# A change to a kernel

A Trainium2 kernel in raw Bass. Each change is traced through the code before it is run; then its result is given, and at the end why.

## The inputs

From the reference program:

~~~python
D_MODEL = 1024
BATCH = 1
SEQ = 512
DEPTH = 2
GRID_W = 64
CTX_LEN = 256
HEAD_DIM = 64
N_Q_HEADS = 8
N_KV_HEADS = 2
GQA_GROUP = N_Q_HEADS // N_KV_HEADS
ATTN_WIDTH = N_Q_HEADS * HEAD_DIM
KV_WIDTH = N_KV_HEADS * HEAD_DIM
CONV_GROUPS = 4
CONV_WIDTH = CONV_GROUPS * 64
CONV_K = 3
FOURIER_GROUPS = 4
FOURIER_GROUP_DIM = 64
FOURIER_WIDTH = FOURIER_GROUPS * FOURIER_GROUP_DIM
N_BRANCHES = 3
D_FF = 4 * D_MODEL
Q_BLOCK = 128
ROPE_THETA = 10000.0
ROPE_HALF = HEAD_DIM // 2
EPS = 1e-6
N_MOD = 6
OFF_B = 0
OFF_C = OFF_B + CONV_WIDTH
OFF_X = OFF_C + CONV_WIDTH
OFF_F = OFF_X + CONV_WIDTH
OFF_Q = OFF_F + FOURIER_WIDTH
OFF_K = OFF_Q + ATTN_WIDTH
OFF_V = OFF_K + KV_WIDTH
OFF_G = OFF_V + KV_WIDTH
IN_WIDTH = OFF_G + N_BRANCHES * D_MODEL
N_EVEN = (DEPTH + 1) // 2
N_ODD = DEPTH // 2
CONF_WIDTH = D_MODEL // 2
CONF_KERNEL = 31
LRU_WIDTH = D_MODEL // 2
LRU_HEADS = 8
LRU_HEAD_DIM = LRU_WIDTH // LRU_HEADS
LRU_CONV = 4
LRU_C = 8.0
AB_OUT = CONF_WIDTH + LRU_WIDTH
def setup_inputs(seed=0):
    out = dict(first_inputs(seed))
    for name, value in second_inputs(seed + 1).items():
        if name != "x":
            out[name + "_2"] = value
    return out
def setup_inputs(seed=0):
    import zlib
    import numpy as np
    out = dict(_drawn_inputs(seed))
    spreads = {}
    factors = {'ctx': 2.874,
     'g_q': 8.0,
     'g_k': 8.0,
     'conf_ln_b_2': 3.896,
     'lru_b_a_2': 22.341,
     'lru_b_x_2': 8.0}
    for name, (base, spread) in spreads.items():
        noise = np.random.default_rng([zlib.crc32(name.encode()), seed]).standard_normal(out[name].shape)
        drawn = base * np.exp(spread * noise) if base else spread * noise
        out[name] = __import__('jax').numpy.asarray(drawn.astype(out[name].dtype))
    for name, factor in factors.items():
        out[name] = (out[name] * factor).astype(out[name].dtype)
    return out
~~~

## The kernel

This version passes the check below. Parts that the changes do not touch are left out, as marked.

~~~python
# ... lines 1 to 3 stand in the diff
from concourse import mybir
F32 = mybir.dt.float32
F32R = mybir.dt.float32r
ALU = mybir.AluOpType
ACT = mybir.ActivationFunctionType
AX_X = mybir.AxisListType.X
P = 128
D = 1024
KB = D // P
SEQ = 512
# ... lines 14 to 21 left out
R = 4
TILE = KB * P
# ... lines 24 to 28 left out
FIRST = 2 * KB
FIRST_IN_RING = {10: 0, 11: 1, 12: 2, 13: 3}
HALF_GROUPS = {(0, "ctx"): (0, 8, 16), (0, "main"): (1, 0, 0), (1, "main"): (1, 0, 0)}
MOD_STEPS = tuple((i, k, s) for i in range(N_MOD) for k in range(KB) for s in range(2 if i < 2 else 1))
MOD_AT = tuple(u for u in range(60) for _ in range(2 if u % 16 == 4 else 1))
MOD_BUFFERS = 3
assert len(MOD_STEPS) == len(MOD_AT)
def mod_last(i, k):
    return max(n for n, (a, b, _) in enumerate(MOD_STEPS) if (a, b) == (i, k))
SHIFT = 96
FRONT = (Z_F, Z_F + 1, Z_K, Z_Q, "dft", Z_Q + 1, "mix", Z_Q + 2, Z_Q + 3,
         Z_C, Z_X, Z_B, Z_C + 1, Z_X + 1, Z_B + 1, Z_K + 1)
HEAD_BLOCKS = (Z_K, Z_Q, Z_Q + 1, Z_Q + 2, Z_Q + 3)
M_ORDER = (6, 7, 0, 1, 2, 3, 4, 5)
# ... lines 43 to 55 stand in the diff
    of, g0, n = HALF_GROUPS[layer, stream]
    out = []
    for i in range(16):
        out.append(("gate", i))
        for g in range(g0 + n * i // 16, g0 + n * (i + 1) // 16):
            out += [("mod", 2 * g), ("mod", 2 * g + 1)]
        if i % 4 == 3:
            out.append(("branch", i // 4))
# ... lines 64 to 79 left out
VCOL, N_VCOL = vector_columns()
def plan():
    steps, at = [], 0
    def add(kind, n, layer=0, stream="main"):
        nonlocal at
        steps.append((kind, layer, stream, at))
        at += n
# ... lines 87 to 98 left out
    add("mod", FIRST)
    add("norm1", 0, 0, "ctx")
    block(0, "ctx")
    block(0, "main")
# ... lines 103 to 109 stand in the diff
    add("ffn", FFN_TILES, 0)
    add("post_ffn", 0, 0)
    add("ml_in", 10)
# ... lines 113 to 118 left out
    return steps, at
def stream_tiles(w):
    out = []
    def cols(m, first, n):
        part = m[:, first:first + n * P].reshape(KB, P, n, P)
# ... lines 124 to 132 left out
    def mix(length):
# ... lines 134 to 140 left out
        for i in range(0, rows.shape[1], TILE):
            t = np.zeros((P, TILE), np.float32)
            part = rows[:, i:i + TILE]
            t[:, :part.shape[1]] = part
            out.append(t)
    def fill(layer, stream):
        w_in, of = w["w_in"][layer], HALF_GROUPS[layer, stream][0]
        for kind, i in fill_tiles(layer, stream):
            if kind == "gate":
                cols(w_in, 14 * P + i % 2 * D + M_ORDER[i // 2] * P, 1)
            elif kind == "mod":
                part = w["w_mod"][of][i % 2 * 512:(i % 2 + 1) * 512, i // 2 * 256:(i // 2 + 1) * 256]
# ... lines 153 to 164 left out
    def ffn(gate, up, down):
        for first, n in FFN_GROUPS:
# ... lines 167 to 169 left out
            for m in range(KB):
                t = np.zeros((P, TILE), np.float32)
                part = down[first * P:(first + n) * P, m * P:(m + 1) * P]
                t[:, :n * P] = part.reshape(n, P, P).transpose(1, 0, 2).reshape(P, n * P)
                out.append(t)
    for kind, layer, stream, at in plan()[0]:
# ... lines 176 to 192 left out
        elif kind == "merge":
            cols(w["w_in"][layer], 14 * P + 2 * D, 8)
            for m in range(0, KB, 2):
                both = [w["w_attn_out"][layer][:, n * P:(n + 1) * P] for n in (m, m + 1)]
                out.append(np.concatenate(both).reshape(KB, P, P).transpose(1, 0, 2).reshape(P, TILE))
# ... lines 198 to 203 left out
        elif kind == "ab":
            m = w["ab_w_in_2"][0]
            cols(m, 12 * P, 4)
            for b in range(4):
                if b == 2:
                    out.append(lru_gates())
                cols(m, b * P, 1)
# ... lines 211 to 222 stand in the diff
            ffn(w["ffn_w_gate_2"][layer], w["ffn_w_up_2"][layer], w["ffn_w_down_2"][layer])
        elif kind == "ml_in":
            t = np.zeros((D, P), np.float32)
# ... lines 226 to 239 left out
    return np.ascontiguousarray(np.stack(out), dtype=np.float32)
# ... lines 241 to 291 left out
    def now(self, sem, more=0):
        n = self.n.get(id(sem), 0) + more
        if self.i is not None and id(sem) in self.per:
# ... lines 295 to 297 left out
    def next(self, sem, n=1):
        self.n[id(sem)] = self.n.get(id(sem), 0) + n
        return self.now(sem)
# ... lines 301 to 309 left out
def build(nc, ws, vecs, mats, ropes, x_in, ctx_in, bv_in, out, upto=None):
    steps, n_tiles = plan()
    if upto is not None:
        n_tiles = steps[upto][3]
        steps = steps[:upto]
    with ExitStack() as stack:
        def sb(name, shape, dt=F32):
            return stack.enter_context(nc.sbuf_tensor(name, shape, dt))
        def sem(name):
            return stack.enter_context(nc.semaphore(name))
        raw = sb("raw", [P, R, TILE])
# ... lines 321 to 326 left out
        y_hi = sb("y_hi", [P, KB, SEQ], F32R)
        y_lo = sb("y_lo", [P, KB, SEQ], F32R)
        z = sb("z", [P, 16, SEQ])
        kv = sb("kv", [P, 12, SEQ], F32R)
# ... lines 331 to 356 left out
        bank = [banks[:, i, :] for i in range(4)]
        ring = stack.enter_context(nc.psum_tensor("ring", [P, R, SEQ], F32))
        ones, ident, head_ones, causal = (mat[:, i * P:(i + 1) * P] for i in range(4))
        kvf = kv[:, :, :].rearrange("p a b -> p (a b)")
        nk = SEQ + CTX
        k_pair = kvf[:, 0:2 * nk].rearrange("p (g k) -> p g k", g=2)
        k_one = kvf[:, 2 * nk:4 * nk].rearrange("p (g k) -> p g k", g=2)
# ... lines 364 to 371 stand in the diff
        thr_row, den_row = xv[one_row, 2, :], xv[one_row, 3, :]
        def v_parts(y, h):
# ... lines 374 to 380 left out
        loaded = [sem(f"loaded{i}") for i in range(R)]
# ... lines 382 to 386 left out
        w_hi_ready = sem("w_hi_ready")
        w_ready = sem("w_ready")
        tile_done = sem("tile_done")
# ... lines 390 to 398 left out
        dve_own = sem("vector_own")
# ... lines 400 to 430 left out
        s_gread = sem("lru_gates_read")
        s_rec = sem("recurrent_input_ready")
# ... lines 433 to 440 stand in the diff
        s_one_less = sem("one_less_square_ready")
        s_drive = sem("drive_root_ready")
# ... lines 443 to 482 left out
        s_first_in = [sem(f"first_mod_weights_loaded{t}") for t in range(FIRST)]
# ... lines 484 to 621 left out
        def square_at(k, first, last=None):
            return scr[:, 2 if k == first else 3 if k == last else k % 2, :]
# ... lines 624 to 628 left out
            return z[:, b:b + 2, :].rearrange("p a b -> p (a b)")
        def mod_sums(i, late=0):
            at0 = 16 * late
# ... lines 632 to 637 stand in the diff
            turns = n // size
            turn[0] = None
            if first + turns * size + LEAD > n_tiles:
# ... lines 641 to 658 left out
        def _(sp):
            sp.dma_start(vec[:, :], vecs).then_inc(s_vec, 16)
            for t in range(FIRST):
                if t in FIRST_IN_RING:
                    sp.wait_ge(s_first, FIRST_IN_RING[t] + 1)
                sp.dma_start(first_tile(t), ws[t]).then_inc(s_first_in[t], 16)
                if t == R - 1:
                    sp.dma_start(mat[:, :], mats).then_inc(s_mat, 16)
                if t == 2 * R - 1:
                    sp.dma_start(xc[:, :, :], ctx_in.rearrange("(k p) t -> p k t", p=P)).then_inc(s_ctx, 16)
                    sp.dma_start(bias_rows, bv_in.rearrange("o (h p) -> (o h) p", p=P)).then_inc(s_bv, 16)
            for u, t in enumerate(FIRST_IN_RING):
                sp.wait_ge(s_first, t + 1)
                sp.dma_start(raw[:, u, :], ws[FIRST + u]).then_inc(loaded[u], 16)
            sp.dma_start(x[:, :, :], x_in.rearrange("(k p) t -> p k t", p=P)).then_inc(s_in, 16)
            def load(t, at_index, after):
                sp.wait_ge(w_ready, after)
                sp.dma_start(raw[:, t % R, :], at_index).then_inc(loaded[t % R], 16)
            def loads(a, b):
                with sp.Fori(0, (b - a) // R, 1) as i:
                    for u in range(R):
                        sp.wait_ge(w_ready, i * R + (a + u - R + 1))
                        sp.dma_start(raw[:, u, :], ws[bass.ds(i * R + (a + u), 1)].rearrange("o p n -> (o p) n"))\
                            .then_inc(loaded[u], 16)
            def mod_load(tile):
# ... lines 684 to 689 stand in the diff
            for t in range(mid, end):
                load(t, ws[t], t - R + 1)
                for tile in range(N_MOD * KB):
                    before = MOD_AT[mod_last(*divmod(tile - MOD_BUFFERS, KB))] if tile >= MOD_BUFFERS else -LEAD - R
# ... lines 694 to 700 stand in the diff
                sp.wait_ge(s_x, 3 * KB + k + 1)
                sp.dma_start(out[k * P:(k + 1) * P, :], x[:, k, :]).then_inc(s_out, 16)
            sp.wait_ge(s_out, 16 * KB)
        @block.scalar
        def _(act):
            C = Counts()
# ... lines 707 to 712 stand in the diff
                nc.scalar.activation(w_hi[:, t % R, :], raw[:, t % R, :], ACT.Copy).then_inc(w_hi_ready, 1)
            def done(c, off=0):
                act.wait_ge(tile_done, off + (c + 1 + R))
# ... lines 716 to 728 left out
            def upper(n, src, dst, bias=None, then=None):
                for k in range(n):
# ... lines 731 to 733 left out
                    if bias is None:
                        nc.scalar.activation(dst(k), src(k), ACT.Copy).then_inc(hi_ready, 1)
# ... lines 736 to 760 left out
            def col(name, i, off):
                at0 = VCOL[name][0] + i
                return vec[:, at0:at0 + 1] if isinstance(off, int) else vec[:, bass.ds(off + at0, 1)]
            def ab(first):
                def tile(n, o, func, bias, scale=1.0):
                    c = first + n
                    split(c)
                    done(c)
                    nc.scalar.activation(o, ring[:, c % R, :], func, bias=bias, scale=scale).then_inc(post, 1)
                def recurrent_upper(b):
                    act.wait_ge(s_rec, b + 1)
                    nc.scalar.activation(y_hi[:, 4 + b, :], xv[:, b, :], ACT.Copy).then_inc(s_rec_hi, 1)
                def value(n, b):
# ... lines 774 to 782 stand in the diff
                        if b < 3:
                            act.wait_ge(s_gate, b + 1)
                        else:
                            done(c)
# ... lines 787 to 792 left out
                    act.sem_inc(post, 1)
# ... lines 794 to 814 left out
                def lru_upper(b):
                    act.wait_ge(s_lru, b + 1)
                    nc.scalar.activation(y_hi[:, 4 + b, :], xv[:, b, :], ACT.Copy).then_inc(s_lru_hi, 1)
                def tap_tile(n):
                    split(first + n)
                    act.wait_ge(post, first + n + R)
                    act.sem_inc(post, 1)
# ... lines 822 to 824 left out
                        recurrent_upper(b - 1)
                value(4, 0)
# ... lines 827 to 861 stand in the diff
                nc.scalar.activation(unused_root[:, :], eps[:, 0:1], ACT.Silu)
                for b in range(4):
# ... lines 864 to 867 left out
            def mix_out(layer, first):
                for u in range(KB):
                    c = first + u
                    if layer or u:
                        split(c)
# ... lines 873 to 878 left out
                    nc.scalar.activation(z[:, u, :], ring[:, c % R, :], ACT.Copy).then_inc(evac, 1)
            def residual_parts(i, first, gain):
                begun(first)
                for k in range(KB):
                    act.wait_ge(s_x, C.next(s_x))
                    nc.scalar.activation(h_hi[:, k, :], x[:, k, :], ACT.Copy, scale=v(gain, k)).then_inc(hi_ready, 1)
# ... lines 885 to 887 left out
                for u in range(4):
# ... lines 889 to 891 left out
                    nc.scalar.activation(first_raw(u), ring[:, c % R, :], ACT.Copy).then_inc(post, 1)
                act.wait_ge(ss_ready, C.next(ss_ready))
                column_roots(SEQ)
            def ffn(layer, first):
# ... lines 896 to 899 left out
                nc.scalar.activation(h_rstd, bank[0][:, :], ACT.Copy).then_inc(s_h_rstd, 1)
# ... lines 901 to 914 left out
            def query_key_parts(h, first=0, last=4):
# ... lines 916 to 920 left out
                for o, src, scale in parts[first:last]:
                    nc.scalar.activation(o, src, ACT.Copy, scale=scale).then_inc(s_qk_hi, 1)
# ... lines 923 to 938 left out
            def ml_in(first):
# ... lines 940 to 943 left out
                nc.scalar.activation(h_rstd, bank[0][:, :], ACT.Copy).then_inc(s_h_rstd, 1)
# ... lines 945 to 994 left out
            def step(ins):
                ins.then_inc(act_own, 1)
                act.wait_ge(act_own, C.next(act_own))
            def mlstm(first):
                prod0 = C.now(s_prod)
                def upper_part(n):
# ... lines 1001 to 1005 left out
                    nc.scalar.activation(kv[:, 8 + 2 * (k % 2), j], scr[:, 2 + k % 2, j], ACT.Copy).then_inc(s_prod_hi, 1)
# ... lines 1007 to 1072 left out
                for h in range(N_HEADS):
                    act.wait_ge(s_normed, h + 1)
                    nc.scalar.activation(y_hi[:, h, :], head_out(h), ACT.Copy).then_inc(hi_ready, 1)
# ... lines 1076 to 1092 left out
            def first_mod(first):
                def row(i):
                    act.wait_ge(s_first, KB * (2 - i))
                    nc.scalar.activation(first_rows(i)[:, 0, :], first_row(i, 0), ACT.Copy).then_inc(s_first_rows, 1)
# ... lines 1097 to 1110 left out
            def v_tile(stream, c):
# ... lines 1112 to 1114 left out
                nc.scalar.activation(z[:, 13, :T], bank[2][:, :T], ACT.Copy).then_inc(evac, 1)
            def v_upper(stream):
# ... lines 1117 to 1119 left out
                nc.scalar.activation(v_hi[:, kt:kt + T // P, :, 0:HEAD].rearrange("p k g d -> p (k g) d"),
                                     bank[3][:, :T].rearrange("p (k d) -> p k d", d=HEAD),
                                     ACT.Copy).then_inc(hi_ready, 1)
            def head_tile(layer, stream, c, n, ss0):
# ... lines 1124 to 1130 left out
                nc.scalar.activation(z[:, b, :T], ring[:, c % R, :T], ACT.Copy, scale=g).then_inc(evac, 1)
            def head_roots(n, T, ss0, rot0=None):
# ... lines 1133 to 1137 left out
                nc.scalar.activation(scr[:, 0, :w * HEAD].rearrange("p (g d) -> p g d", d=HEAD),
                                     head_rstd(n, w).rearrange("p (g o) -> p g o", o=1).to_broadcast([P, w, HEAD]),
                                     ACT.Copy).then_inc(s_head_rows, 1)
# ... lines 1141 to 1148 left out
            def front(layer, stream, first):
                T, nf = length(stream), mix_tiles(stream)
                def z_tile(c, block):
                    split(c)
                    done(c)
                    nc.scalar.activation(z[:, block, :T], ring[:, c % R, :T], ACT.Copy).then_inc(evac, 1)
# ... lines 1155 to 1164 left out
                for tt in range(T // P):
                    nc.scalar.activation(y_hi[:, 4 + tt, :], bank[tt][:, :], ACT.Copy).then_inc(hi_ready, 1)
# ... lines 1167 to 1191 left out
            def attention(layer, stream, first):
# ... lines 1193 to 1196 left out
                def fill(i):
                    for t, k in fl.share(i):
# ... lines 1199 to 1212 left out
                        elif kind == "mod" and n % 2:
                            done(c)
                            nc.scalar.activation(fl.rows(n // 2), fl.bank(fl.job[t])[0:4, 0:256],
                                                 ACT.Copy).then_inc(s_gate_read, 1)
                def unnormed(h):
# ... lines 1218 to 1220 left out
                    nc.scalar.activation(z[s, Z_Q + b, :T], ps[0:HEAD, :T], ACT.Copy).then_inc(s_on, 1)
# ... lines 1222 to 1291 left out
            def merge(layer, stream, first):
# ... lines 1293 to 1306 left out
                for j in range(4):
                    split(first + KB + j)
                    for m in (2 * j, 2 * j + 1):
                        act.wait_ge(t_ready, C.next(t_ready))
                        nc.scalar.activation(h_hi[:, m, :T], z[:, m, :T], ACT.Copy, scale=0.5).then_inc(hi_ready, 1)
# ... lines 1312 to 1329 left out
            def kv_norm1(first):
# ... lines 1331 to 1336 left out
                nc.scalar.activation(z[:, CTX_K, :CTX], ring[:, first % R, :CTX], ACT.Copy, scale=v("gk1")).then_inc(evac, 1)
                norm(1, "main", first, 0)
                done(first + 1)
                nc.scalar.activation(z[:, 13, :CTX], ring[:, (first + 1) % R, :CTX], ACT.Copy).then_inc(evac, 1)
# ... lines 1341 to 1345 left out
            act.sem_inc(w_hi_ready, FIRST)
# ... lines 1347 to 1394 left out
        def _(pe):
            C = Counts()
            def three(o, a_hi, a_lo, b_hi, b_lo, start, stop):
                nc.tensor.matmul(o, a_hi, b_hi, start=start, stop=False)
                nc.tensor.matmul(o, a_hi, b_lo, start=False, stop=False)
                return nc.tensor.matmul(o, a_lo, b_hi, start=False, stop=stop)
            def ready(c, off=0):
                pe.wait_ge(w_ready, off + (c + 1))
                pe.wait_ge(post, off + (c + 1))
            def w(c, k, n=P):
                return w_hi[:, c % R, k * n:(k + 1) * n], w_lo[:, c % R, k * n:(k + 1) * n]
            def product(c, T, a_hi, a_lo, blocks=range(KB), o=None, last=True, first_k=0, before=None):
                o = ring[:, c % R, :T] if o is None else o
                for n, k in enumerate(blocks):
                    if before:
                        before(k)
                    m = three(o, *w(c, k), a_hi[:, k, :T], a_lo[:, k, :T], n == 0, n == len(blocks) - 1)
                if last:
                    m.then_inc(tile_done, 1)
            def abreast(c, n, T, k0, off=0):
                for u in range(n):
                    ready(c + u, off)
                for k in range(KB):
                    if k0 is not None:
                        pe.wait_ge(lo_ready, k0 + k + 1)
                    for u in range(n):
                        m = three(ring[:, (c + u) % R, :T], *w(c + u, k), h_hi[:, k, :T], h_lo[:, k, :T], k == 0, k == KB - 1)
                        if k == KB - 1:
                            m.then_inc(tile_done, 1)
# ... lines 1424 to 1543 left out
            def front(layer, stream, first):
# ... lines 1545 to 1566 left out
                m.then_inc(tile_done, 1)
# ... lines 1568 to 1571 left out
                for parity in range(2):
                    at0 = parity * 2 * nkt
# ... lines 1574 to 1583 left out
                    if parity or nf > 1:
                        m.then_inc(tile_done, 1)
# ... lines 1586 to 1609 left out
            def attention(layer, stream, first):
# ... lines 1611 to 1627 left out
                def fill(i):
                    for t, k in fl.share(i):
                        (kind, n), c, job = fl.tiles[t], first + t, fl.job[t]
                        if k == 0:
                            pe.wait_ge(w_ready, c + 1)
# ... lines 1633 to 1652 left out
                        if k == 7:
                            m.then_inc(tile_done, 1)
# ... lines 1655 to 1761 left out
            def merge(stream, first):
# ... lines 1763 to 1770 left out
                for j in range(4):
                    c = first + KB + j
                    ready(c)
                    for i, o in enumerate((ring[:, c % R, :T], bank[j][:, :T])):
                        for k in range(4):
                            m = three(o, *w(c, 4 * i + k), y_hi[:, 4 + k, :T], y_lo[:, 4 + k, :T], k == 0, k == 3)
                        m.then_inc(tile_done if i else s_part, 1)
# ... lines 1778 to 1826 left out
            def ab(first):
                k0 = C.now(lo_ready)
                C.next(lo_ready, KB)
                def tile(n):
                    ready(first + n)
                    product(first + n, SEQ, h_hi, h_lo)
                abreast(first, 3, SEQ, k0)
                for n in range(3, AB_LRU):
                    tile(n)
                pe.wait_ge(s_rec_lo, 4)
                c = first + AB_LRU
                ready(c)
                for b in range(4):
                    if b >= 2:
                        pe.wait_ge(s_gread, 2 * (b - 1))
                    for i in range(2):
# ... lines 1843 to 1862 stand in the diff
                    if b == 3:
                        m.then_inc(s_mean, 1)
                def mixed(n, blocks):
                    c = first + AB_TILES + n
                    for k in blocks:
                        if k < 4:
                            pe.wait_ge(s_conf_lo, k + 1)
                        m = three(ring[:, c % R, :], *w(c, k), y_hi[:, k, :], y_lo[:, k, :], k == 4, k == 3)
                    if k == 3:
                        m.then_inc(tile_done, 1)
# ... lines 1873 to 1924 left out
            def four_abreast(first):
                k0 = C.now(lo_ready)
                C.next(lo_ready, KB)
                def block(u, k):
                    c = first + u
                    m = three(ring[:, c % R, :], *w(c, k), h_hi[:, k, :], h_lo[:, k, :], k == 0, k == KB - 1)
                    if k == KB - 1:
                        m.then_inc(tile_done, 1)
# ... lines 1933 to 1981 left out
            def mlstm(first):
# ... lines 1983 to 1992 left out
                def fill(h, steps):
                    for s in steps:
                        t, k = 2 * h + s // 8, s % 8
                        c, gate = first + t, t % 2 or h == 7
                        if k == 0:
                            pe.wait_ge(w_ready, c + 1)
# ... lines 1999 to 2007 left out
                        if k == 7:
                            m.then_inc(tile_done, 1)
# ... lines 2010 to 2098 left out
                for k in range(KB):
# ... lines 2100 to 2105 left out
                    for u in range(2):
                        m = three(ring[:, (c + u) % R, :], *w(c + u, k), y_hi[:, k, :], y_lo[:, k, :], k == 0, k == KB - 1)
                        if k == KB - 1:
                            m.then_inc(tile_done, 1)
                    if k == 0:
                        total(N_HEADS - 1)
            pe.sem_inc(tile_done, FIRST + R)
# ... lines 2113 to 2153 left out
        def _(dve):
            C = Counts()
            def step(ins, sem=dve_own):
                ins.then_inc(sem, 1)
                dve.wait_ge(sem, C.next(sem))
# ... lines 2159 to 2161 left out
            def posted():
                dve.sem_inc(post, 1)
                C.next(post)
            def done(c, off=0):
                dve.wait_ge(tile_done, off + (c + 1 + R))
            def f(ap):
                return ap.bitcast(F32)
# ... lines 2169 to 2174 stand in the diff
                nc.vector.tensor_tensor(w_lo[:, u, :], raw[:, u, :], f(w_hi[:, u, :]), ALU.subtract).then_inc(w_ready, 1)
            def lower(n, src, dst, hi, bias=None, before=None):
                if before:
                    before(0)
                for k in range(n):
# ... lines 2180 to 2182 left out
                    step(nc.vector.scalar_tensor_tensor(dst(k), src(k), bias(k) if bias else 0.0, f(hi(k)),
                                                   ALU.add, ALU.subtract), lo_ready)
            def both(src, hi, lo):
                step(nc.vector.tensor_copy(hi, src))
                step(nc.vector.tensor_tensor(lo, src, f(hi), ALU.subtract), lo_ready)
# ... lines 2188 to 2206 left out
            def first_shift(k):
                if k == 2:
# ... lines 2209 to 2211 left out
                    dve.sem_inc(s_first_shift, 1)
# ... lines 2213 to 2215 left out
            def normed_parts(T, src, gain_of, shift_of=None, kept=None, shift_made=None):
# ... lines 2217 to 2220 left out
                for k in range(KB + lag):
# ... lines 2222 to 2231 left out
                    if k >= lag:
                        n = k - lag
                        dve.wait_ge(hi_ready, C.next(hi_ready))
                        nc.vector.scalar_tensor_tensor(h_lo[:, n, :T], scr[:, n % 4, :T], shift_of(n) if shift_of else 0.0,
                                                       f(h_hi[:, n, :T]), ALU.add, ALU.subtract).then_inc(lo_ready, 1)
# ... lines 2237 to 2246 left out
            def squares_done():
                dve.sem_inc(s_acc, 1)
# ... lines 2249 to 2264 left out
            def x_add(h):
# ... lines 2266 to 2270 left out
                else:
                    dve.wait_ge(s_x_sq, 1)
                    dve.sem_inc(s_x_added, 1)
# ... lines 2274 to 2328 left out
            def front(layer, stream, first):
# ... lines 2330 to 2384 left out
                dve.sem_inc(s_free, 1)
# ... lines 2386 to 2399 left out
            def query_parts(h, T):
# ... lines 2401 to 2404 left out
                nc.vector.tensor_tensor(y_lo[0:HEAD, slot, :T], z[s, Z_Q + b, :T], f(y_hi[s, slot, :T]),
                                        ALU.subtract).then_inc(s_q, 1)
                C.next(s_q, 2)
            def attention(layer, stream, first):
# ... lines 2409 to 2451 left out
                def parts():
# ... lines 2453 to 2457 left out
                    nc.vector.tensor_tensor(y_lo[:, b, :T], src, f(y_hi[:, b, :T]), ALU.subtract).then_inc(s_p, 1)
# ... lines 2459 to 2471 left out
                for h in range(N_HEADS):
# ... lines 2473 to 2497 left out
                    if h == N_HEADS - 2:
                        dve.sem_inc(post, len(fl.tiles) - R + 1)
# ... lines 2500 to 2512 left out
                dve.sem_inc(post, R - 1 if main else len(fl.tiles))
# ... lines 2514 to 2518 left out
            def merge(stream, first):
# ... lines 2520 to 2540 left out
                dve.sem_inc(s_free, 1)
# ... lines 2542 to 2672 left out
            def ab(first):
                def lower_tile(n):
                    lower_w(first + n)
                def recurrent(b):
                    dve.wait_ge(post, first + b + 1 + R)
                    o = xv[:, b, :]
                    for back in range(4):
# ... lines 2680 to 2682 left out
                        else:
                            ins = nc.vector.scalar_tensor_tensor(o[:, back:], z[:, 8 + b, 0:SEQ - back], w_col,
                                                                 o[:, back:], ALU.mult, ALU.add)
                        if back < 3:
# ... lines 2687 to 2689 left out
                def recurrent_lower(b):
                    dve.wait_ge(s_rec_hi, b + 1)
                    nc.vector.tensor_tensor(y_lo[:, 4 + b, :], xv[:, b, :], f(y_hi[:, 4 + b, :]), ALU.subtract)\
                        .then_inc(s_rec_lo, 1)
                def conv_input(b):
# ... lines 2695 to 2704 stand in the diff
                    for n in range(start, stop):
                        back = DVE_TAPS[n]
                        w_col = v("conf_w", 4 * (CONF_WIDTH - 1 - back) + b)
                        if n == 0:
                            dve.wait_ge(s_ci, b + 1)
                            ins = nc.vector.tensor_scalar(o, z[:, b, :], w_col, v("conf_b", b), ALU.mult, ALU.add)
                        else:
                            dve.wait_ge(dve_own, written[b])
                            ins = nc.vector.scalar_tensor_tensor(o[:, back:], z[:, b, 0:SEQ - back], w_col, o[:, back:],
                                                                 ALU.mult, ALU.add)
                        written[b] = issue(ins)
# ... lines 2716 to 2733 left out
                def lru_out(b):
                    dve.wait_ge(dve_own, written["s", b])
                    nc.vector.tensor_tensor(xv[:, b, :], xv[:, b, :], z[:, 12 + b, :], ALU.mult).then_inc(s_lru, 1)
                def lru_lower(b):
                    dve.wait_ge(s_lru_hi, b + 1)
# ... lines 2739 to 2750 stand in the diff
                    if b:
                        recurrent_lower(b - 1)
# ... lines 2753 to 2790 stand in the diff
                drive(2)
                lru_out(0)
                scan(1)
                lower_tile(18)
                drive(3)
                lru_out(1)
# ... lines 2797 to 2822 stand in the diff
                dve.wait_ge(s_ln_root, 1)
                nc.vector.reciprocal(rstd_cols, root_cols).then_inc(s_ln_rstd, 1)
                dve.wait_ge(s_ln_spread, 1)
                for b in range(5):
# ... lines 2827 to 2830 left out
                    if b:
                        dve.wait_ge(s_conf_hi, b)
                        nc.vector.tensor_tensor(y_lo[:, b - 1, :], z[:, 3 + b, :], f(y_hi[:, b - 1, :]), ALU.subtract)\
                            .then_inc(s_conf_lo, 1)
                C.next(post, AB_TILES)
            def residual_parts(i, first, mixed, gain):
                column_rstd(SEQ, between=lambda: lower_w(first))
                for k in range(KB + 2):
# ... lines 2839 to 2841 left out
                    if 1 <= k <= KB:
                        dve.wait_ge(hi_ready, C.next(hi_ready))
                        nc.vector.scalar_tensor_tensor(h_lo[:, k - 1, :], x[:, k - 1, :], v(gain, k - 1),
                                                       f(h_hi[:, k - 1, :]), ALU.mult, ALU.subtract).then_inc(lo_ready, 1)
# ... lines 2846 to 2979 left out
            def gate_rows_made():
# ... lines 2981 to 2990 left out
                dve.sem_inc(s_row, 1)
            def mlstm(first):
# ... lines 2993 to 3068 left out
                dve.sem_inc(post, 15)
# ... lines 3070 to 3080 left out
            dve.sem_inc(post, FIRST + R)
            C.next(post, FIRST + R)
            dve.sem_inc(w_ready, FIRST)
# ... lines 3084 to 3170 left out
        "ws": stream_tiles(w), "vecs": vector_table(w), "mats": mats, "ropes": ropes,
# ... lines 3172 to 3184 left out
~~~

## The check

Each version is built for the chip and then run in the instruction-level simulator with its race detector on. The run must end, and the outputs must be finite and agree with the reference within bounds. A version can fail by a data race, a semaphore race, a deadlock, NaN or inf, wrong values, a read of memory that it has not written, or a refusal by the build. The simulator fills memory that was never written with NaN and refuses most reads of bytes that still belong to an earlier tile.

## Change 1, to the kernel above

~~~diff
--- before.py
+++ after.py
@@ -1,3 +1,4 @@
+import itertools
 from contextlib import ExitStack
 import numpy as np
 import concourse.bass as bass
@@ -43,13 +44,16 @@
 CONF_WIDTH = 31
 QK_ORDER = (0, 4, 1, 5, 2, 6, 3, 7)
 WARM, WARM_MIXED, WARM_POST = (4, 2, 8), (0, 2, 11), (2, 2, 11)
-PE_TAPS = tuple(range(1, 17))
-DVE_TAPS = (0,) + tuple(range(17, CONF_WIDTH))
+TAP_STEPS = 6
+DVE_TAPS = (0,) + tuple(range(4 * TAP_STEPS + 1, CONF_WIDTH))
 PAD = 16
 FF_SQUARES = 7
 LATE_SUMS = 4
 AB_GATE_TILE = (5, 7, 10, 12)
-AB_LRU, AB_GELU, AB_TAPS, AB_TILES = 8, 13, 17, 25
+AB_LRU, AB_GELU, AB_GAP, AB_TAPS, AB_TILES = 8, 13, 17, 18, 21
+AB_COLUMNS = (12, 14, 17, 19)
+def tap_at(b, j, i):
+    return divmod((4 * b + j) * TAP_STEPS + i, 32)
 def mix_tiles(stream):
     return 2 if stream == "main" else 1
 def fill_tiles(layer, stream):
@@ -103,7 +107,7 @@
     add("kv_norm1", 2, 1, "main")
     block(1, "main")
     add("pre_mix", 0, 0)
-    add("ab", 17 + 2 * 4)
+    add("ab", AB_TILES)
     add("mix_out", 8, 0)
     add("post_mix", 0, 0)
     add("pre_ffn", 0, 0)
@@ -211,12 +215,12 @@
                 cols(m, (4 + b) * P, 1)
             cols(m, 8 * P, 4)
             taps = w["conf_conv_w_2"][0]
-            for b in range(4):
-                for first in PE_TAPS[::8]:
-                    t = np.zeros((P, 8, P), np.float32)
-                    for j in range(8):
-                        t[np.arange(P), j, np.arange(P)] = taps[CONF_WIDTH - 1 - first - j, b * P:(b + 1) * P]
-                    out.append(t.reshape(P, TILE))
+            t = np.zeros((AB_TILES - AB_GAP, P, 32, 32), np.float32)
+            c = np.arange(32)
+            for b, j, i, s in itertools.product(range(4), range(4), range(TAP_STEPS), range(4)):
+                n, g = tap_at(b, j, i)
+                t[1 + n, 32 * s + c, g, c] = taps[CONF_WIDTH - 2 - s - 4 * i, b * P + 32 * j + c]
+            out.extend(t.reshape(-1, P, TILE))
         elif kind == "mix_out":
             cols(w["ml_w_out_2"][0] if layer else w["ab_w_out_2"][0], 0, 8)
         elif kind == "ffn":
@@ -364,8 +368,9 @@
         v_hi = kvf[:, 4 * nk:6 * nk].rearrange("p (k g d) -> p k g d", k=KT_ALL, g=2)
         v_lo = kvf[:, 6 * nk:8 * nk].rearrange("p (k g d) -> p k g d", k=KT_ALL, g=2)
         xv = xc[:, :, :].rearrange("p a b -> p (a b)").rearrange("p (a b) -> p a b", b=SEQ)
-        cin = kvf[:, 0:2 * 4 * (PAD + SEQ)].rearrange("p (a b n) -> p a b n", a=2, b=4)
-        cin_hi, cin_lo = cin[:, 0, :, :], cin[:, 1, :, :]
+        def conv_columns(b):
+            o = kv[:, 4 * b:4 * b + 4, :] if b < 3 else y_hi[:, 0:4, :]
+            return o.bitcast(F32)
         gate_rows = slice(32, 40)
         row = (xv[gate_rows, 2, :], xv[gate_rows, 3, :])
         one_row = slice(0, 1)
@@ -433,8 +438,8 @@
         s_rec_hi = sem("recurrent_input_upper")
         s_rec_lo = sem("recurrent_input_lower")
         s_ci = sem("conv_input_ready")
-        s_ci_hi = sem("conv_input_upper")
-        s_ci_lo = sem("conv_input_lower")
+        s_columns = [sem(f"conv_columns_loaded{b}") for b in range(4)]
+        s_pe_taps = sem("taps_of_tensor_engine_done")
         s_gx = sem("gated_input_ready")
         s_dec = sem("decays_ready")
         s_dec_sq = sem("decays_squared")
@@ -632,6 +637,8 @@
             return bank[2 + i % 2][:, at0:at0 + 2 * KB].rearrange("p (j s) -> p j s", s=2)
         def summed_after(u):
             return [i for i in range(N_MOD) if u == MOD_AT[mod_last(i, KB - 1)] + 2]
+        ab_first = next(at0 for kind, layer, stream, at0 in steps if kind == "ab")
+        raw_tiles = range(ab_first + AB_GAP, ab_first + AB_TILES)
         ff_main = next(at0 for kind, layer, stream, at0 in steps if (kind, layer, stream) == ("ff", 0, "main"))
         turn = [None]
         def grouped(eng, n, first, body, C, per=None, size=R):
@@ -684,6 +691,12 @@
                 if tile >= MOD_BUFFERS:
                     sp.wait_ge(s_mod_read, mod_last(*divmod(tile - MOD_BUFFERS, KB)) + 1)
                 sp.dma_start(mod_weights(tile), ws[n_tiles + tile]).then_inc(s_mod_in[tile % MOD_BUFFERS], 16)
+            def shifted_columns(b):
+                sp.wait_ge(s_ci, b + 1)
+                for s in range(4):
+                    for j in range(4):
+                        sp.dma_start(conv_columns(b)[32 * s:32 * s + 32, j, 1 + s:], z[32 * j:32 * j + 32, b, 0:SEQ - 1 - s])\
+                            .then_inc(s_columns[b], 16)
             mid = -(-ff_main // R) * R
             end = mid + 64
             loads(FIRST + R, mid)
@@ -694,7 +707,21 @@
                     if t == max(mid, ff_main + before + LEAD + R):
                         mod_load(tile)
             last = n_tiles // R * R
-            loads(end, last)
+            ab0 = ab_first // R * R
+            ab1 = -(-(ab_first + AB_TILES + R) // R) * R
+            loads(end, ab0)
+            for t in range(ab0, ab1):
+                n = t - ab_first
+                if n == AB_GAP:
+                    sp.wait_ge(w_ready, t - R + 1)
+                    sp.sem_inc(loaded[t % R], 16)
+                else:
+                    if AB_TAPS <= n - R < AB_TILES:
+                        sp.wait_ge(tile_done, t + 1)
+                    load(t, ws[t], t - R + 1)
+                if n in AB_COLUMNS:
+                    shifted_columns(AB_COLUMNS.index(n))
+            loads(ab1, last)
             for t in range(last, n_tiles):
                 load(t, ws[t], t - R + 1)
             for k in range(KB):
@@ -707,6 +734,10 @@
             def split(c, off=0):
                 t = c + LEAD
                 if isinstance(off, int) and t >= n_tiles:
+                    return
+                if isinstance(off, int) and t in raw_tiles:
+                    act.wait_ge(w_hi_ready, t)
+                    act.sem_inc(w_hi_ready, 1)
                     return
                 act.wait_ge(loaded[t % R], off * (16 // R) + 16 * ((t - FIRST) // R + 1))
                 act.wait_ge(tile_done, off + (t + 1))
@@ -774,9 +805,6 @@
                     tile(n, z[:, b, :], ACT.Identity, half_b[:, b:b + 1], 0.5)
                 def gate(n, b):
                     tile(n, z[:, 4 + b, :], ACT.Tanh, half_b[:, 4 + b:5 + b], 0.5)
-                def conv_input_upper(b):
-                    act.wait_ge(s_ci, b + 1)
-                    nc.scalar.activation(cin_hi[:, b, PAD:], z[:, b, :], ACT.Copy).then_inc(s_ci_hi, 1)
                 def lru_gates(c):
                     split(c)
                     for b in range(4):
@@ -827,35 +855,32 @@
                 recurrent_upper(3)
                 gate(5, 0)
                 value(6, 1)
-                conv_input_upper(0)
                 gate(7, 1)
                 lru_gates(first + AB_LRU)
-                conv_input_upper(1)
                 decays()
                 value(9, 2)
                 powers()
                 gate(10, 2)
                 power_squares()
                 value(11, 3)
-                conv_input_upper(2)
                 gate(12, 3)
                 act.wait_ge(s_one_less, 4)
                 tile(13, z[:, 12, :], ACT.Gelu_apprx_tanh, v("ab_b", 8))
-                conv_input_upper(3)
                 for b in range(1, 4):
                     tile(AB_GELU + b, z[:, 12 + b, :], ACT.Gelu_apprx_tanh, v("ab_b", 8 + b))
                 tap_tile(17)
                 drive_roots()
-                for n in range(18, 22):
-                    tap_tile(n)
-                for b in range(3):
-                    lru_upper(b)
-                    tap_tile(22 + b)
+                tap_tile(18)
+                lru_upper(0)
+                lru_upper(1)
+                lru_upper(2)
+                tap_tile(19)
                 lru_upper(3)
-                split(first + AB_TILES)
+                tap_tile(20)
                 for b in range(4):
                     act.wait_ge(s_cent, b + 1)
                     nc.scalar.activation(scr[:, b, :], z[:, 4 + b, :], ACT.Square).then_inc(s_ln_sq, 1)
+                split(first + AB_TILES)
                 act.wait_ge(s_var, 1)
                 nc.scalar.activation(root_cols, small[:, 8:12], ACT.Sqrt, bias=eps[:, 0:1], scale=1.0 / (4 * P))\
                     .then_inc(s_ln_root, 1)
@@ -1843,20 +1868,23 @@
                         m = three(bank[2 * (b % 2) + i][:, :], *w(c, 4 * i + b), y_hi[:, 4 + b, :], y_lo[:, 4 + b, :],
                                   True, True)
                     m.then_inc(s_gate if b < 3 else tile_done, 1)
-                for n in range(AB_LRU + 1, AB_TAPS):
+                for n in range(AB_LRU + 1, AB_GAP):
                     tile(n)
                 pe.wait_ge(s_gread, 8)
                 for b in range(4):
-                    pe.wait_ge(s_ci_lo, b + 1)
-                    for n, back in enumerate(PE_TAPS):
-                        c, j = first + AB_TAPS + 2 * b + n // 8, n % 8
-                        if j == 0:
-                            ready(c)
-                        s = slice(PAD - back, PAD - back + SEQ)
-                        m = three(bank[b][:, :], *w(c, j), cin_hi[:, b, s], cin_lo[:, b, s], n == 0,
-                                  n == len(PE_TAPS) - 1)
-                        if j == 7:
-                            m.then_inc(tile_done, 1)
+                    pe.wait_ge(s_columns[b], 16 * 16)
+                    if b < 3:
+                        t = first + AB_TAPS + b
+                        pe.wait_ge(loaded[t % R], 16 * ((t - FIRST) // R + 1))
+                    for i in range(TAP_STEPS):
+                        for j in range(4):
+                            n, g = tap_at(b, j, i)
+                            m = nc.tensor.matmul(bank[b][32 * j:32 * j + 32, 4 * i:],
+                                                 raw[:, (first + AB_TAPS + n) % R, 32 * g:32 * g + 32],
+                                                 conv_columns(b)[:, j, 0:SEQ - 4 * i], start=i == 0, stop=i == TAP_STEPS - 1)
+                            if (i, j) == (0, 0) and b != 1:
+                                m.then_inc(tile_done, 1)
+                    m.then_inc(s_pe_taps if b < 3 else tile_done, 1)
                 def mean(b):
                     pe.wait_ge(s_conv, C.next(s_conv))
                     m = nc.tensor.matmul(bank[0][:, :], ones, z[:, 4 + b, :], start=b == 0, stop=b == 3)
@@ -2169,6 +2197,10 @@
             def lower_w(c, off=0):
                 t = c + LEAD
                 if isinstance(off, int) and t >= n_tiles:
+                    return
+                if isinstance(off, int) and t in raw_tiles:
+                    dve.wait_ge(w_ready, t)
+                    dve.sem_inc(w_ready, 1)
                     return
                 u = t % R
                 dve.wait_ge(w_hi_ready, off + (t + 1))
@@ -2695,10 +2727,6 @@
                     dve.wait_ge(post, first + AB_GATE_TILE[b] + 1 + R)
                     nc.vector.scalar_tensor_tensor(z[:, b, :], z[:, 4 + b, :], 1.0, z[:, b, :], ALU.add, ALU.mult)\
                         .then_inc(s_ci, 1)
-                def conv_input_lower(b):
-                    dve.wait_ge(s_ci_hi, b + 1)
-                    nc.vector.tensor_tensor(cin_lo[:, b, PAD:], z[:, b, :], f(cin_hi[:, b, PAD:]), ALU.subtract)\
-                        .then_inc(s_ci_lo, 1)
                 written = {}
                 def taps(b, start, stop):
                     o = z[:, 4 + b, :]
@@ -2739,12 +2767,13 @@
                     nc.vector.tensor_tensor(y_lo[:, 4 + b, :], xv[:, b, :], f(y_hi[:, 4 + b, :]), ALU.subtract)\
                         .then_inc(s_lru_lo, 1)
                 def all_taps(b):
-                    done(first + AB_TAPS + 2 * b + 1)
+                    if b < 3:
+                        dve.wait_ge(s_pe_taps, b + 1)
+                    else:
+                        done(first + AB_TILES - 1)
                     dve.wait_ge(dve_own, written[b])
                     nc.vector.tensor_tensor(z[:, 4 + b, :], bank[b][:, :], z[:, 4 + b, :], ALU.add).then_inc(s_conv, 1)
                     C.next(s_conv)
-                for part in (cin_hi, cin_lo):
-                    step(nc.vector.memset(f(part[:, :, 0:PAD]), 0.0))
                 for b in range(4):
                     lower_tile(b)
                     recurrent(b)
@@ -2753,38 +2782,38 @@
                 lower_tile(4)
                 recurrent_lower(3)
                 lower_tile(5)
+                for b in range(4):
+                    step(nc.vector.memset(conv_columns(b)[:, :, 0:4], 0.0))
                 conv_input(0)
                 lower_tile(6)
-                taps(0, 0, 6)
+                taps(0, 0, 4)
                 lower_tile(7)
-                conv_input_lower(0)
-                taps(0, 6, 9)
+                taps(0, 4, 7)
                 conv_input(1)
-                taps(0, 9, 12)
                 lower_tile(8)
-                taps(0, 12, 15)
-                taps(1, 0, 2)
-                conv_input_lower(1)
+                taps(1, 0, 3)
                 lower_tile(9)
-                taps(1, 2, 6)
                 gated_inputs()
                 lower_tile(10)
-                taps(1, 6, 10)
+                taps(1, 3, 5)
                 conv_input(2)
-                taps(1, 10, 12)
                 lower_tile(11)
                 one_less_squares()
-                taps(1, 12, 15)
+                taps(1, 5, 7)
                 lower_tile(12)
-                conv_input_lower(2)
+                taps(2, 0, 2)
                 conv_input(3)
-                for n in range(0, 15, 3):
-                    for k in range(n, n + 3):
-                        taps(2, k, k + 1)
-                        taps(3, k, k + 1)
-                    lower_tile(13 + n // 3)
-                    if n == 3:
-                        conv_input_lower(3)
+                lower_tile(13)
+                taps(3, 0, 2)
+                taps(2, 2, 3)
+                for k in range(2, 7):
+                    taps(3, k, k + 1)
+                    if k < 6:
+                        taps(2, k + 1, k + 2)
+                    if k in (3, 5):
+                        lower_tile(14 + k // 4)
+                lower_tile(16)
+                lower_tile(17)
                 drive(0)
                 drive(1)
                 scan(0)
@@ -2797,26 +2826,22 @@
                 all_taps(0)
                 scan(2)
                 lru_lower(0)
-                lower_tile(19)
                 lru_out(2)
                 scan(3)
                 lru_lower(1)
+                all_taps(1)
+                lru_out(3)
+                lru_lower(2)
+                lower_tile(19)
+                lru_lower(3)
+                all_taps(2)
                 lower_tile(20)
-                lru_out(3)
-                lower_tile(21)
-                lru_lower(2)
-                all_taps(1)
-                lower_tile(22)
-                lower_tile(23)
-                all_taps(2)
-                lru_lower(3)
-                lower_tile(24)
-                lower_tile(25)
                 all_taps(3)
                 dve.wait_ge(s_mean, 1)
                 for b in range(4):
                     o = z[:, 4 + b, :]
                     nc.vector.scalar_tensor_tensor(o, bank[0][:, :], -1.0 / (4 * P), o, ALU.mult, ALU.add).then_inc(s_cent, 1)
+                lower_tile(AB_TILES)
                 dve.wait_ge(s_ln_sum, 1)
                 nc.vector.tensor_reduce(small[:, 8:12], bank[1][:, 0:16].rearrange("p (b t) -> p t b", b=4), AX_X, ALU.add)\
                     .then_inc(s_var, 1)
~~~

### Trace

1. Hunks in order.
   - Constants: `TAP_STEPS = 6`, `DVE_TAPS` = (0, 25..30), `AB_GAP, AB_TAPS, AB_TILES = 17, 18, 21`, `AB_COLUMNS`, `tap_at`.
   - Plan: 21 tiles for `ab` instead of 25.
   - Stream: four diagonal tap tiles become one zero tile plus three packed tiles.
   - Buffers: `cin_hi/lo` go. `conv_columns(b)` takes kv slots 4b..4b+3 for b<3 and `y_hi` slots 0..3 for b=3.
   - Semaphores: `s_ci_hi/lo` go; `s_columns[4]` and `s_pe_taps` come.
   - `raw_tiles` = `ab_first`+17..+20.
   - SP: `shifted_columns`, and an unrolled load section.
   - ACT: raw branch in `split`, uppers removed, splits reordered.
   - PE: fp32 matmuls straight from `raw` into `bank[b]`.
   - DVE: raw branch in `lower_w`, memsets, fewer taps, reordered lowers.

2. Do the tap indices agree? The host writes `taps[CONF_WIDTH - 2 - s - 4 * i]`, so back = 1+s+4i. With s 0..3 and i 0..5 this covers 1..24, and DVE takes 0 and 25..30, so all 31 appear once. A column row 32s+c holds z[32j+c, q-1-s] at column q. Output starts at 4i, so position p gets z[p-4i-1-s], which is that back. DMA lengths are 512-(1+s) on both sides. The last read column is 511-4i, in range. `tap_at(3,3,5)` = divmod(95,32) = (2,31), so three tiles suffice. On the host `t[1 + n, ...]` puts tap tile n at stream index 18+n, and PE reads slot `(first + AB_TAPS + n) % R`. These match.

3. Who writes columns 0..3? `step(nc.vector.memset(conv_columns(b)[:, :, 0:4], 0.0))` for all b comes before `conv_input(0)`. SP issues only after `sp.wait_ge(s_ci, b + 1)`, so the DMAs that overwrite columns 1..3 of the s<3 rows come after the memset. For s=3, columns 0..3 stay zero and column 4 is z[0]. No unwritten byte is read.

4. Are the target buffers free? DVE reaches the memsets after `recurrent(3)`, which waited for ACT's post of an ab tile, so PE's earlier reads of kv and `y_hi` are past. Inside ab, printed lines write `y_hi` 4..7 and, for the conformer uppers, slots 0..3 only after the mean, hence after b=3's taps. kv slots beyond the former 4224 columns and `y_hi` 0..3 might serve the LRU gates or decays. Those lines are left out, so this stays open.

5. Column completion: 16 DMAs of 16 make 256, and PE waits `s_columns[b], 16 * 16`. Only the complete total is awaited, which is the safe form under the DMA page's rule on shared semaphores. z[0..3] is not rewritten until mix_out, behind PE's wait.

6. Matmul legality: K=128, M=32, output partitions 32j, both operands fp32 (kv and `y_hi` through `bitcast(F32)`). The four j groups are open together in one bank. The Trainium skill's PSUM page makes `first_mm` clear bank × written quadrant, and groups in different quadrants are independent. i=0 writes all 512 columns, and later steps write a suffix. Banks are free after `pe.wait_ge(s_gread, 8)`.

7. `tile_done` count: increments at the first matmul of b=0, b=2, b=3 and at the end of b=3, so four for tiles 17..20.
   - Tile 18 (g 0..31) serves b=0 and part of b=1; its increment is at b=2.
   - Tile 19 serves b=1 and b=2; its increment is at b=3.
   - Tile 20 serves b=2 and b=3; its increment is at the end.

   Matmuls complete in program order per the Trainium skill, so each increment follows the last reader. Loads are awaited: b=0 for tile 18, b=1 for 19, b=2 for 20.

8. Slot reuse of `raw`. Tile 18's load waits w_ready ≥ first+15, tile 14 lowered. Tiles 22, 23, 24 add `sp.wait_ge(tile_done, t + 1)`, which is tile t-4 done, so 18, 19, 20 are consumed. Tile 21 has no such wait, but tile 17 was never loaded and tile 13 is lowered. `ab1` is at least first+25, so n=24 lies in the unrolled part. The count drops by 4, keeping slot alignment of later steps.

9. Counts of `loaded`: the gap tile gets `sp.sem_inc(loaded[t % R], 16)` after w_ready ≥ first+14, when tile 13's load has been observed. Tile 21's wait needs both increments. Tile 22's DMA starts only after PE observed tile 18's. In `split` and `lower_w`, `wait_ge(..., t)` before `sem_inc` orders the sequencer increment behind the asynchronous one. No ambiguous wait appears.

10. Can SP's blocking on `s_ci` starve a load? LEAD is left out; the first ab call and the `split` order suggest 3, which is used here.
    - Columns 0 come after load 12; `conv_input(0)` needs lowers to tile 8 and gate tile 5.
    - Columns 1 come after load 14; `conv_input(1)` needs lowers to 10.
    - Columns 2 come after gap 17; `conv_input(2)` needs lowers to 13.
    - Columns 3 come after load 19; `conv_input(3)` needs lowers to 15.

    Each needed load is already issued. With LEAD 2 the needs are smaller.

11. Tail order. ACT: split 18 (tile 21) needs tile 17 done, PE b=0. `lru_upper(0..2)` needs `lru_out(0..2)`, which on DVE precede `lower_tile(19)`. Split 19 needs tile 18 done, PE b=2, which waits for no DVE tap result. `lru_lower(3)` follows `lru_out(3)` and ACT's upper 3, after split 19. Split 20 needs tile 19 done. No cycle. `lower_tile(18)` survives in the retained lines, so lowers 13..21 each occur once. Posts for 17..20 are four, matching `C.next(post, AB_TILES)`.

12. `split(first + AB_TILES)` and `lower_tile(AB_TILES)` now follow the centring, so tile 24 is ready only after `s_mean`. Would PE need it earlier? If `mixed(3, ...)` stood before `mean(3)` there would be a deadlock. The calls are left out. After the mean, neither ACT's squares nor DVE's centring waits for tile 24, so an order with `mixed(3)` later is clean.

13. Results of taps: `all_taps(b)` waits `s_pe_taps` b+1, or `done(first + AB_TILES - 1)` for b=3. `mean(0)` reuses bank 0 only after `s_conv`, the reader's increment. DVE tap trips: b=0 0..3, 4..6; b=1 0..2, 3..4, 5..6; b=2 0..1, 2, then 3..6; b=3 0..1, 2..6. Seven each.

14. Weighing: no printed line fails. The riskiest new access is PE's direct read of `raw` while SP refills it, closed by `sp.wait_ge(tile_done, t + 1)`. What remains is hidden: the PE order around `mixed`, and other users of kv beyond the former 4224 columns and `y_hi` 0..3. The forecast is a pass, with a late-lowered tile deadlock or a buffer clash as the alternatives.

Verdict before the run: it passes the check (chance of passing: 77 in 100).

### Result

The version passed the check. It also gave the right result on a Trainium2 chip.

## Why change 1 passed

A near version failed with a data race:

~~~text
RaceCondition: Single-core race (core 0)
WRITE(kv) without proper synchronization with prior op READ(kv) which is PE instruction #10305, but this WRITE is only synchronized with PE instructions through #10297.
Prior Instruction I-13664 :  PE Matmult out=[dt.float32@ring_set+512:[[2048, 128], [1, 512]]] in=[dt.float32r@kv_set+5632:[[6144, 128], [1, 512]], dt.float32r@ones_r_set:[[128, 128], [1, 128]]] start_tensor_calc=True stop_tensor_calc=True tile_size=(128, 128) tile_position=(0, 0) 
Current Instruction I-23389 : DVE Memset wait:S[vector_own]>=631 out=[dt.float32@kv_set+4096:[[6144, 128], [512, 4], [1, 4]]] mode=Const constant=0  update:S[vector_own]++1
~~~

From that version to this one:

~~~diff
--- before.py
+++ after.py
@@ -2776,6 +2776,4 @@
                     C.next(s_conv)
                 for b in range(4):
-                    step(nc.vector.memset(conv_columns(b)[:, :, 0:4], 0.0))
-                for b in range(4):
                     lower_tile(b)
                     recurrent(b)
@@ -2785,4 +2783,6 @@
                 recurrent_lower(3)
                 lower_tile(5)
+                for b in range(4):
+                    step(nc.vector.memset(conv_columns(b)[:, :, 0:4], 0.0))
                 conv_input(0)
                 lower_tile(6)
~~~

The easiest place to break is the zeroing of the column buffers. `conv_columns(b)` now covers kv slots 4b to 4b+3 for b below 3, which reach past the old `cin` area, and an earlier step still uses those slots.

In the near version the four memsets stood before the first `recurrent(b)`. Its message names the DVE memset at `kv_set+4096` (slots 8 to 11, so b=2) against PE read #10305 at `kv_set+5632` (slot 11), a matmul into ring slot 1. DVE was ordered only behind PE #10297. Both write and read cover columns 0 to 3 of slot 11.

Here the memsets follow `recurrent(0)` to `recurrent(3)`. Each runs `dve.wait_ge(post, first + b + 1 + R)`. ACT's `tile` posts an ab tile only after `done(c)`, hence after PE's matmuls for it. Matmuls complete in program order, by the skill's TensorE page, so the earlier kv read is finished too. The rule is that a buffer's new writer, when the last reader is on another engine, must wait on something that cannot complete before that reader has completed. The message shows the missing edge and the code supplies it.

The later column DMAs wait on `s_ci`, which DVE raises after the memsets.

The trace in hindsight. The forecast was right. Step 4 decided it: it names the post waited for by `recurrent(3)`, exactly what the near version lacked; `recurrent(0)` already gives that order.

Step 1 is false in "four diagonal tap tiles": the old code made eight, two for each of four blocks, and eight becoming four gives the drop of 4 used in step 8.

Step 10 took LEAD as 3, and step 11's "split 18 (tile 21)" uses the same value; its definition is not printed. Steps 4 and 12 left open other users of kv beyond the former 4224 columns and `y_hi` 0..3, and the PE order around `mixed`. The pass settles these for the checker, and the chip run gave the right result.

To carry over. When a buffer moves onto more of a shared tensor, find the last reader of the newly covered slots on every engine, and check that the first write, even a small memset of padding, follows a wait that this reader's completion precedes.
